# A change to a kernel

A Trainium2 kernel in raw Bass. Each change is traced through the code before it is run; then its result is given, and at the end why.

## The inputs

From the reference program:

~~~python
D_MODEL = 1024
BATCH = 1
SEQ = 256
DEPTH = 2
GRID_W = 64
HEAD_DIM = 128
ATTN_WIDTH = D_MODEL
N_HEADS = ATTN_WIDTH // HEAD_DIM
N_KV_HEADS = 2
GROUP = N_HEADS // N_KV_HEADS
KV_WIDTH = N_KV_HEADS * HEAD_DIM
Q_BLOCK = 128
ROPE_THETA = 10000.0
ROPE_HALF = HEAD_DIM // 2
POOL_WINDOWS = (2, 4, 8, 16)
N_POOL_GROUPS = 4
POOL_WIDTH = D_MODEL // 2
POOL_GROUP_DIM = POOL_WIDTH // N_POOL_GROUPS
IN_COLS = ATTN_WIDTH + 2 * KV_WIDTH + POOL_WIDTH + 2 * D_MODEL
N_PEER_HEADS = 8
PEER_QUERY_DIM = 512
SUBKEY_DIM = PEER_QUERY_DIM // 2
N_KEYS = 128
N_EXPERTS = N_KEYS * N_KEYS
PEER_TOPK = 16
TOKEN_BLOCK = 128
N_ADA = 6
EPS = 1e-6
DEPTH_2 = 4
N_MIXERS = 3
HEAD_DIM_2 = 64
ROT_DIM = HEAD_DIM_2 // 4
ROPE_THETA_2 = 500000.0
NORM_EPS = 1e-6
D_FF = 4 * D_MODEL
DIFF_HEADS = D_MODEL // (2 * HEAD_DIM_2)
DIFF_QK_WIDTH = DIFF_HEADS * 2 * HEAD_DIM_2
DIFF_V_DIM = 2 * HEAD_DIM_2
DIFF_IN = 2 * DIFF_QK_WIDTH + DIFF_HEADS * DIFF_V_DIM
DENSE_Q_BLOCK = 128
MOBA_TOPK = 3
def setup_inputs(seed=0):
    out = dict(first_inputs(seed))
    for name, value in second_inputs(seed + 1).items():
        if name != "x":
            out[name + "_2"] = value
    return out
def setup_inputs(seed=0):
    import zlib
    import numpy as np
    out = dict(_drawn_inputs(seed))
    spreads = {}
    factors = {'q_norm_w': 8.0,
     'k_norm_w': 8.0,
     'pool_scale': 2.972,
     'mlp_norm_g_2': 3.204,
     'diff_lam_q2_2': 4.059,
     'diff_subln_g_2': 3.852,
     'swa_b_in_2': 25.668,
     'swa_sinks_2': 18.377,
     'final_norm_g_2': 7.86}
    for name, (base, spread) in spreads.items():
        noise = np.random.default_rng([zlib.crc32(name.encode()), seed]).standard_normal(out[name].shape)
        drawn = base * np.exp(spread * noise) if base else spread * noise
        out[name] = __import__('jax').numpy.asarray(drawn.astype(out[name].dtype))
    for name, factor in factors.items():
        out[name] = (out[name] * factor).astype(out[name].dtype)
    return out
~~~

## The kernel

This version passes the check below. Parts that the changes do not touch are left out, as marked.

~~~python
from contextlib import ExitStack
import concourse.bass as bass
import numpy as np
from concourse import mybir
F32 = mybir.dt.float32
F32R = mybir.dt.float32r
I32 = mybir.dt.int32
U32 = mybir.dt.uint32
ALU = mybir.AluOpType
ACT = mybir.ActivationFunctionType
AX = mybir.AxisListType.X
P = 128
D = 1024
S = 256
NT = S // P
KC = D // P
UC = 512
RING = 4
RING2 = 2
NPC = 4
# ... lines 21 to 72 left out
        lo = np.clip(tok - w // 2, 0, S)
        hi = np.clip(tok + w // 2, 0, S)
        m = ((k >= lo[:, None]) & (k < hi[:, None])) / (hi - lo)[:, None].astype(np.float64) - np.eye(S)
        pools.append(m.T.reshape(NT, P, S))
    put("pool", np.stack(pools).astype(np.float32).transpose(2, 0, 1, 3))
    put("inv", np.broadcast_to((np.float32(500000.0) ** (-np.arange(0, ROT, 2, dtype=np.float32) / np.float32(ROT))).astype(np.float32), (P, 8)))
    put("iota", np.broadcast_to(np.arange(16, dtype=np.float32), (P, 16)))
    row = np.arange(P)
    put("m8", (row[:, None, None] % 8 == np.arange(8)[None, :, None]) & np.ones((1, 1, 16), bool))
    put("g16", row[:, None] // 8 == np.arange(16)[None, :])
    put("m32", np.arange(32)[None, None, :] == 8 * np.arange(4)[None, :, None] + row[:, None, None] // 16)
    return t
class Mixer:
    def __init__(self, nsub, join, width, vcol, kshare, vshare, nblk, scale, mask):
        self.nsub, self.join, self.width, self.vcol = nsub, join, width, vcol
        self.kshare, self.vshare, self.nblk, self.scale, self.mask = kshare, vshare, nblk, scale, mask
        self.nout = nsub // join
    def score_operands(self, s):
        if self.nsub == 8:
            return s, 8 + s // self.kshare, 0, 128
        c = s % 2
        return s // 2, 8 + s // self.kshare, 64 * c, 64 * c + 64
    def head_at(self, i, lag):
        d = i - self.join - lag
        return d // self.join if d >= 0 and d % self.join == 0 and d // self.join < self.nout else None
    def keys(self, t):
        return S if self.mask == "zero" else (t + 1) * P
    def blocks(self):
        return [(kt, t) for kt in range(NT) for t in range(NT) if kt * P < self.keys(t)]
    def v_at(self, o):
        c = self.vcol + self.width * (o // self.vshare)
        return c, c + self.width
GQA = Mixer(8, 1, 128, 1280, 4, 4, 10, 128.0 ** -0.5, "zero")
DIFF = Mixer(16, 2, 128, 2048, 2, 1, 16, 0.125, "causal")
MOBA = Mixer(16, 1, 64, 2048, 2, 1, 16, 0.125, "causal")
# ... lines 108 to 114 stand in the diff
        self.ring = ring
        self.unit = 0
        self.lin = 0
        self.tr = 0
        self.norm = 0
        self.xn = 0
        self.x = 0
        self.xh = 0
        self.sc = 0
        self.out = 0
        self.pn = 0
        self.slot = [0] * ring
    def next_slot(self):
        s = self.unit % self.ring
        self.unit += 1
        self.slot[s] += 1
        return s, 16 * self.slot[s]
FIRST_UNITS = ([(("ada", 4), 2), (("in", 1), 1), (("ada", 5), 3), (("in", 2), 0), (("ada", 6), 2),
                (("in", 3), 1), (("ada", 7), 3), (("in", 4), 0), (("in", 5), 1), (("ada", 8), 2), (("in", 6), 0),
                (("ada", 9), 3), (("in", 7), 1)])
# ... lines 135 to 140 stand in the diff
SUMS = [("ada", 4), ("ada", 5), ("ada", 6), ("ada", 7), ("ada", 8), ("ada", 9), ("mix", 0), ("mix", 1), ("mix", 2),
        ("ada", 10), ("ada", 11), ("mix", 3)]
SUM_AT = {u: q for q, u in enumerate(SUMS)}
def unit_table():
    at, n = {}, [0] * RING
    for u, slot in FIRST_UNITS + LATER_UNITS:
        n[slot] += 1
        at[u] = (slot, 16 * n[slot])
    return at
UNIT_AT = unit_table()
FIRST_ADA = [("ada", n) for n in range(4, 10)]
INS1 = ["x", "c", "ada_w", "ada_b", "norm_mix_w", "w_in", "q_norm_w", "k_norm_w", "w_attn_o",
        "pool_mix_w", "pool_scale", "w_pool_o", "w_out", "norm_ffn_w", "w_query", "sub_keys",
        "expert_u", "expert_v", "final_norm_w"]
INS2 = ["positions_2", "attn_norm_g_2", "mlp_norm_g_2", "diff_w_in_2", "diff_w_out_2",
        "diff_lam_q1_2", "diff_lam_k1_2", "diff_lam_q2_2", "diff_lam_k2_2", "diff_subln_g_2",
        "moba_w_in_2", "moba_w_out_2", "swa_w_in_2", "swa_b_in_2", "swa_sinks_2", "swa_w_out_2",
        "mlp_w_up_2", "mlp_w_down_2", "final_norm_g_2"]
def program(nc, T, out):
    with ExitStack() as ctx:
        def sb(name, shape, dt=F32):
            return ctx.enter_context(nc.sbuf_tensor(name, shape, dt))
        def sem(name):
            return ctx.enter_context(nc.semaphore(name))
        ctx.enter_context(nc.allow_non_contiguous_dma(reason="small parameter vectors"))
        const = sb("const", [P, CRES])
        def cst(name):
            lo, hi = COFF[name]
            return const[:, lo:hi]
        ident = cst("ident")
        x = sb("x_res", [P, NT, D])
        xn = sb("xn", [P, NT, D])
        xT_at = nc.sbuf_base
        xT = sb("xT", [P, KC, S])
        tokb_at = nc.sbuf_base
        tokb = sb("tokb", [P, NT, D])
# ... lines 177 to 273 left out
        def split_tensor(name, shape, at):
            return nc.alloc_sbuf_tensor_at(name, shape, F32R, offset=at)
# ... lines 276 to 316 left out
        tr_used = sem("transposes_copied")
# ... lines 318 to 324 left out
        qk_ready = sem("qk_ready")
# ... lines 326 to 393 left out
        cleared = [ld, sk_ld, mix_ld, [s_par, s_wide, s_poolw, x_ready, n_sq, n_rec, n_rstd,
                   xn_ready, tr_done, tr_used, lin_done, lin_used, p_tr, p_col, s_ada,
                   acc_ready, qk_ready, hn_sq, hn_rs, sc_done, sc_used, sm_max,
# ... lines 397 to 402 left out
        def wait_loop(eng, s, value, alone=False):
            eng.wait_ge(s, value)
            if alone and not isinstance(value, int):
                eng.sem_inc(waits_met, 1)
        def layer_end(eng, l):
            eng.sem_inc(arrive, 1)
# ... lines 409 to 411 left out
        def _(sp):
# ... lines 413 to 436 left out
            for l in range(DEPTH):
# ... lines 438 to 522 left out
                sp.sem_inc(go, 1)
            C = Counts(RING2)
            C.slot[0] = -1
            for i, m in enumerate(MIXERS2):
                slot = i // 3
                if m is DIFF:
# ... lines 529 to 557 left out
                with sp.Fori(0, 3) as r:
                    for k, src in enumerate((down[2 * r], up[2 * r + 2], down[2 * r + 1], up[2 * r + 3])):
                        wait_loop(sp, lo_ready, 16 * r + NPC * (u0 + k - RING2 + 1))
                        at = (u0 + k) % RING2
                        dst = ring[:, at, :, :].rearrange("p k n -> p (k n)")
                        sp.dma_start(dst.rearrange("p (k n) -> p k n", k=KC if k % 2 else 4), src).then_inc(ld[at], 16)
# ... lines 564 to 571 left out
        def _(pe):
            def tr_group(C, srcs):
                if C.tr >= 2:
                    pe.wait_ge(tr_used, C.tr - 1)
                for n, src in enumerate(srcs):
                    mm = pe.transpose(psT[:, C.tr % 2, n * P:(n + 1) * P], src, ident)
                mm.then_inc(tr_done, 1)
                C.tr += 1
# ... lines 580 to 597 left out
            def linear_by_k(C, lhs, kc, rhs, at):
# ... lines 599 to 601 left out
                for k in range(kc):
                    at(k)
# ... lines 604 to 608 left out
            def head_columns(C, b0, ready):
                pe.wait_ge(qk_ready, ready)
                for b in range(b0, b0 + 8, 2):
                    if b0:
                        pe.wait_ge(tr_used, C.tr - 3)
# ... lines 614 to 617 left out
                    C.tr += 1
            def swa_columns(C, b):
                for n in range(4):
                    blk, t = b + n // 2, n % 2
                    src = xn[:, t, (blk - 8) * P:(blk - 7) * P] if b == 8 else proj[:, t, blk * P:(blk + 1) * P]
                    mm = pe.transpose(swa_bank(b)[:, n * P:(n + 1) * P], src, ident)
                mm.then_inc(tr_done, 1)
                C.tr += 1
# ... lines 626 to 629 left out
            def first_linear(C, n, at):
# ... lines 631 to 633 left out
                for p in range(NPC):
                    at(p)
# ... lines 636 to 645 left out
            def gqa_columns(C, b, free=None):
                if free is not None:
                    pe.wait_ge(tr_used, free)
# ... lines 649 to 652 left out
                C.tr += 1
            def attention(C, m, v_piece=None, late=None, v_at=DENSE_AT):
                if v_piece is not None:
                    v_piece(0)
                pe.wait_ge(tr_used, C.tr)
                for i in range(m.nsub + 4):
                    if v_piece is not None and i in v_at:
                        v_piece(v_at[i])
                    if late is not None:
                        late(i)
                    if i < m.nsub:
                        g = C.sc + i
                        qb, kb, lo, hi = m.score_operands(i)
                        if g >= 2:
                            pe.wait_ge(sc_used, g - 1)
                        for t in range(NT):
                            n = m.keys(t)
                            mm = pe.matmul(psS[:, g % 2, t * S:t * S + n], qkT[lo:hi, qb, t * P:(t + 1) * P],
                                           qkT[lo:hi, kb, 0:n], start=True, stop=True)
                        mm.then_inc(sc_done, 1)
                    o = m.head_at(i, 2)
                    if o is not None:
                        g = C.out + o
                        pe.wait_ge(*((ex_done, C.sc + o + 1) if m.join == 1 else (pn_done, C.pn + o + 1)))
                        if g >= 2:
                            pe.wait_ge(pt_copied, g - 1)
                        for n, (kt, t) in enumerate(m.blocks()):
                            mm = pe.transpose(psT[:, g % 2, n * P:(n + 1) * P],
                                              pr[:, g % 2, t, kt * P:(kt + 1) * P], ident)
                        mm.then_inc(pt_done, 1)
                    o = m.head_at(i, 3)
                    if o is not None:
                        if v_piece is not None and o * m.width in (0, UC):
                            pe.wait_ge(lin_used, C.lin - (o == 0))
                        values(C, m, o)
                C.sc += m.nsub
                C.out += m.nout
                C.pn += m.nout if m.join == 2 else 0
            def values(C, m, o):
# ... lines 692 to 695 left out
                a, b = m.v_at(o)
# ... lines 697 to 728 left out
            with pe.Fori(0, DEPTH) as l:
# ... lines 730 to 732 left out
                C.tr = 0
                norm(C)
                def sums_in(n):
                    def at(p):
# ... lines 737 to 740 left out
                    return at
# ... lines 742 to 761 left out
                pe.wait_ge(qk_ready, 1)
# ... lines 763 to 765 left out
                for i in range(3):
                    gqa_columns(C, 2 + 2 * i, C.tr - 1 if i < 2 else None)
                pe.wait_ge(lin_used, C.lin)
                attention(C, GQA)
                pe.wait_ge(pt_copied, C.out)
                pe.wait_ge(pv_used, 4)
                tr0 = C.tr
# ... lines 773 to 777 left out
                def heads_at(k):
                    if k % 2 == 0:
                        pe.wait_ge(tr_used, tr0 + k // 2 + 1)
# ... lines 781 to 793 left out
                tr1 = C.tr
# ... lines 795 to 802 left out
                def rest_merged(k):
                    if k % 2 == 0:
                        pe.wait_ge(tr_used, tr1 + k // 2 + 1)
# ... lines 806 to 818 left out
                pe.wait_ge(tr_used, C.tr)
# ... lines 820 to 886 left out
                pe.sem_inc(v_free, NSET)
# ... lines 888 to 918 left out
            pe.wait_ge(p_col, 1)
            def row_groups(C, first, used=None):
                if used is None:
                    pe.wait_ge(x_ready, 1)
                else:
                    pe.wait_ge(lin_used, used)
                for k in range(2 * first, 2 * first + 4, 2):
                    tr_group(C, [x[:, t, (k + b) * P:(k + b + 1) * P] for b in range(2) for t in range(NT)])
            def linear2(cols, tr0=None, between=None):
                for p in range(NPC):
                    if tr0 is not None:
                        pe.wait_ge(tr_used, tr0 + p + 1)
                    linear_piece(cols, p)
                    if between is not None:
                        between(p)
            def linear_piece(cols, p):
                pair = 2 * (C.lin % 2)
                if p == 0 and C.lin >= 2:
                    pe.wait_ge(lin_used, C.lin - 1)
                pe.wait_ge(lo_ready, NPC * C.unit + p + 1)
                for t in range(NT):
                    for kk in range(2):
                        k = 2 * p + kk
                        tok = slice(t * P, (t + 1) * P)
                        w = [ws[:, p, q, kk * cols:(kk + 1) * cols] for q in range(2)]
                        mm = three(lin[:, pair + t, 0:cols], (xh[:, k, tok], xl[:, k, tok]), w,
                                   k == 0, k == KC - 1)
                mm.then_inc(pc_used, 1)
                if p == NPC - 1:
                    C.next_slot()
                    C.lin += 1
            for i, m in enumerate(MIXERS2):
                if i == 0:
                    row_groups(C, 0)
                tr0, lin0 = C.tr - 2, C.lin
                def second_half(p):
# ... lines 955 to 965 stand in the diff
                    linear2(UC)
                    pe.wait_ge(qk_ready, QK_BASE[i] + 1)
                    swa_columns(C, 8)
                    linear2(256)
# ... lines 970 to 976 stand in the diff
                        linear2(UC)
                    head_columns(C, 0, QK_BASE[i] + 1)
                    linear2(UC)
                    head_columns(C, 8, QK_BASE[i] + 2)
                    attention(C, m, lambda p: linear_piece(UC, p), v_at=SPREAD_AT if m is DIFF else DENSE_AT)
                pe.wait_ge(pt_copied, C.out)
                pe.wait_ge(pv_used, C.out)
                pe.wait_ge(tok_ready, i + 1)
                tr1 = C.tr
                def head_group(g):
                    tr_group(C, [tokb[:, t, (2 * g + b) * P:(2 * g + b + 1) * P] for b in range(2) for t in range(NT)])
                def later_heads(p):
                    if p < 2:
                        head_group(2 + p)
                head_group(0)
                head_group(1)
                linear2(UC, tr1, later_heads)
                lin1 = C.lin
                def first_half(p):
                    if p == 1:
                        row_groups(C, 0, lin1)
                linear2(UC, None, first_half)
                tr2 = C.tr - 2
                ub = i * 8
                def up(n, b, q0):
                    if not (isinstance(n, int) and n + ub < 2):
                        wait_loop(pe, rl_done, n + (ub - 1))
                    for p in range(NPC):
                        wait_loop(pe, lo_ready, q0 + (p + 1))
                        for k in range(KC):
                            w = [ws[:, p, q, k * P:(k + 1) * P] for q in range(2)]
                            mm = three((psS, psT)[b][:, p // 2, (p % 2) * S:(p % 2 + 1) * S], w,
                                       (xh[:, k, :], xl[:, k, :]), k == 0, k == KC - 1)
                        mm.then_inc(pc_used, 1)
                def first_up(q0):
                    if ub:
                        pe.wait_ge(rl_done, ub - 1)
                    for kh in range(2):
                        for p in range(NPC):
                            if kh == 0:
                                pe.wait_ge(lo_ready, q0 + p + 1)
                            if p == 0:
                                pe.wait_ge(tr_used, tr2 + 2 + 2 * kh)
# ... lines 1020 to 1068 left out
        def _(act):
# ... lines 1070 to 1092 left out
            def attention(C, m, beside=None):
                for i in range(m.nsub + 2):
                    if beside is not None:
                        beside(i)
                    if m.head_at(i, 1) is not None:
                        g = C.out + m.head_at(i, 1)
                        act.wait_ge(pt_done, g + 1)
                        if g >= 2:
                            act.wait_ge(pv_done, g - 1)
                        n = P * len(m.blocks())
                        act.activation(pT[:, g % 2, :, :].rearrange("p a s -> p (a s)")[:, 0:n], psT[:, g % 2, 0:n],
                                       ACT.Copy).then_inc(pt_copied, 1)
                    if i < m.nsub:
                        g = C.sc + i
                        act.wait_ge(*((sm_max, i + 1) if m is SWA else (sc_used, g + 1)))
                        o = C.out + i // m.join
                        if m.join == 1:
                            if o >= 2:
                                act.wait_ge(pt_done, o - 1)
                        elif i >= 4:
                            act.wait_ge(pn_done, C.pn + i // 2 - 1)
                        for t in range(NT):
                            if m.join == 1:
                                to = pr[:, g % 2, t, 0:m.keys(t)]
                            else:
                                to = pair_exp(i, t)[:, 0:m.keys(t)]
                            low = (st[:, 12 + 2 * (g % 2) + t:13 + 2 * (g % 2) + t] if m is SWA else smax[:, g % 2, t:t + 1])
                            a = act.activation(to, sm[:, g % 2, t, 0:m.keys(t)], ACT.Exp, bias=low, scale=-1.0,
                                               accum_out=esum[:, i, t:t + 1])
                        if m is SWA:
                            a = act.activation(esink[:, i, :], st[:, 12 + 2 * (g % 2):14 + 2 * (g % 2)],
                                               ACT.Exp, bias=sinks[:, i:i + 1])
                        a.then_inc(ex_done, 1)
                C.sc += m.nsub
                C.out += m.nout
                C.pn += m.nout if m.join == 2 else 0
# ... lines 1129 to 1131 left out
            with act.Fori(0, DEPTH) as l:
# ... lines 1133 to 1136 left out
                def first_high(n, p):
# ... lines 1138 to 1144 left out
                    act.activation(part(p, 0, "flat", D), raw_unit(slot)[:, p * D:(p + 1) * D], ACT.Copy).then_inc(hi_ready, 1)
# ... lines 1146 to 1181 left out
                attention(C, GQA)
                act.activation(st[:, 11:12], cst("iota")[:, 0:1], ACT.Sqrt)
                C.x += 1
                act.wait_ge(tr_used, 4 + 5 + 4 + 4)
# ... lines 1186 to 1205 left out
                act.wait_ge(tr_used, 6 * KC // 2 + 1)
# ... lines 1207 to 1245 left out
            def high_at(slot, landed, q0, kind, w, first=False, pieces=range(NPC)):
                if pieces[0] == 0:
                    wait_loop(act, *((in0_ld, 16 * DEPTH + 16) if isinstance(landed, int) and landed == 0 else (ld[slot], landed)))
                for p in pieces:
                    if not first:
                        wait_loop(act, pc_used, q0 + (p + 1 - NPC))
                    act.activation(part(p, 0, kind, w), raw_piece(slot, p, kind, w), ACT.Copy).then_inc(hi_ready, 1)
            def high(kind="flat", w=D):
                q0 = NPC * C.unit
                slot, landed = C.next_slot()
                high_at(slot, landed, q0, kind, w, first=(q0 == 0))
            def high_with_xT(C, gains, kind="flat", w=D):
                q0 = NPC * C.unit
                slot, landed = C.next_slot()
                high_at(slot, landed, q0, kind, w, first=(q0 == 0), pieces=range(0, 2))
                xT_high(C, gains, 0, 4)
                high_at(slot, landed, q0, kind, w, first=(q0 == 0), pieces=range(2, NPC))
                xT_high(C, gains, 4, KC)
            def xT_high(C, gains, k0=0, k1=KC):
                for k in range(k0, k1, 2):
                    act.wait_ge(tr_done, C.tr + 1)
                    if gains is None:
                        a = act.activation(xh[:, k:k + 2, :].rearrange("p k s -> p (k s)"), psT[:, C.tr % 2, :], ACT.Copy)
                    else:
                        for b in range(2):
                            a = act.activation(xh[:, k + b, :], psT[:, C.tr % 2, b * S:(b + 1) * S], ACT.Copy,
                                               scale=gains[:, k + b:k + b + 1])
                    a.then_inc(xh_ready, 1)
                    C.tr += 1
            for i, m in enumerate(MIXERS2):
                if m is DIFF:
                    act.wait_ge(lam_x, 3 * (i // 3) + 1)
                    act.activation(st[:, 8:10], st[:, 6:8], ACT.Exp).then_inc(lam_x, 1)
                n_in, widths = (4, [2 * cols for _, cols in SWA_UNITS]) if m is SWA else (6, [D] * 6)
                high_with_xT(C, pcol[:, 8 * i:8 * i + 8], w=widths[0])
                row_squares(C)
                row_rstd(C, i)
                def projected(n, done):
                    act.wait_ge(pc_used, done)
                    pair = 2 * (C.lin % 2)
                    for t in range(NT):
                        a = act.activation(proj[:, t, n * UC:(n + 1) * UC], lin[:, pair + t, :], ACT.Copy, scale=st[:, 4 + t:5 + t])
                    a.then_inc(lin_used, 1)
                    C.lin += 1
                C.tr += m.nblk // 2
                for n in range(1, n_in):
                    high(w=widths[n])
                    if m is not SWA:
                        projected(n - 1, NPC * (C.unit - 1))
                if m is SWA:
                    C.lin += n_in
                v_done = NPC * C.unit
                o_slot, o_landed = C.next_slot()
# ... lines 1299 to 1307 stand in the diff
                if m is DIFF:
                    act.activation(st[:, 62:63], cst("iota")[:, 1:2], ACT.Sqrt)
                    act.wait_ge(hn_sq, i // 3 + 1)
                    act.activation(st[:, 44:60], st[:, 24:40], ACT.Sqrt).then_inc(hn_rs, 1)
                xT_high(C, None if m is not DIFF else pcol[:, 64 + 8 * (i // 3):72 + 8 * (i // 3)])
                high()
                C.x += 1
                C.lin += 2
                high_with_xT(C, pcol[:, 32 + 8 * i:40 + 8 * i], "block")
                row_squares(C)
                ub = i * 8
                def relu(n, b):
                    wait_loop(act, pc_used, (2 * n - 1) * NPC + (q + NPC) if not isinstance(n, int) else q + (NPC if n == 0 else 2 * n * NPC))
                    if not (isinstance(n, int) and n + ub < 2):
                        wait_loop(act, a_done, n + (ub - 1))
                    act.activation(rl(b), (psS, psT)[b][:, :, :].rearrange("p b n -> p (b n)"), ACT.Relu).then_inc(rl_done, 1)
                def act_high(n, b):
                    wait_loop(act, sq_done, n + (ub + 1))
                    act.activation(a_s[:, b, 0, :], rl(b), ACT.Copy).then_inc(ahi_done, 1)
                q = NPC * (C.unit - 1)
                high("block")
                relu(0, 0)
                act_high(0, 0)
                s2 = C.next_slot()
                s3 = C.next_slot()
                with act.Fori(0, 3) as r:
                    for b in range(2):
                        n = 2 * r + (b + 1)
                        landed = 32 * r + 16 * b
                        q0 = 16 * r + (q + (2 + 2 * b) * NPC)
                        high_at(s2[0], landed + s2[1], q0, "flat", D)
                        relu(n, 1 - b)
                        high_at(s3[0], landed + s3[1], q0 + NPC, "block", D)
                        act_high(n, 1 - b)
                for _ in range(10):
                    C.next_slot()
# ... lines 1344 to 1347 left out
                high_at(slot, landed, q0, "flat", D, pieces=range(0, 2))
                act_high(7, 1)
                high_at(slot, landed, q0, "flat", D, pieces=range(2, NPC))
# ... lines 1351 to 1356 left out
        def _(dve):
# ... lines 1358 to 1368 left out
            def norm(C, gain_row=None):
# ... lines 1370 to 1373 left out
                dve.sem_inc(n_rec, 1)
# ... lines 1375 to 1384 left out
            def row_stats(C):
# ... lines 1386 to 1388 left out
                dve.sem_inc(n_rec, 1)
                C.norm += 1
            def tr_copy(C, dst, scale=None, shift=None, bank=None):
                dve.wait_ge(tr_done, C.tr + 1)
                for b in range(2):
                    src = (psT[:, C.tr % 2, :] if bank is None else bank)[:, b * S:(b + 1) * S]
# ... lines 1395 to 1400 left out
                ins.then_inc(tr_used, 1)
                C.tr += 1
# ... lines 1403 to 1407 left out
            def residual_unit(C, gates, n):
# ... lines 1409 to 1417 left out
                if n == 1:
                    dve.wait_ge(lin_used, C.lin)
                    dve.sem_inc(x_ready, 1)
                    C.x += 1
            def low_at(slot, q0, kind, w, pieces=range(NPC)):
                for p in pieces:
# ... lines 1424 to 1426 left out
            def low(C, kind="flat", w=D):
# ... lines 1428 to 1430 left out
            def residual_half(C, n, ready, row_scale=None):
# ... lines 1432 to 1442 left out
                if n == 1:
                    dve.wait_ge(lin_used, C.lin)
                    dve.sem_inc(x_ready, 1)
                    C.x += 1
            def low_with_xT(C, gains, second_half, early, kind="flat", w=D):
# ... lines 1448 to 1456 left out
            def xT_low(C, gains, k0=0, k1=KC):
                for k in range(k0, k1, 2):
                    C.xh += 1
                    dve.wait_ge(xh_ready, C.xh)
                    if gains is None:
                        ins = dve.tensor_tensor(xl[:, k:k + 2, :].rearrange("p k s -> p (k s)"), psT[:, C.tr % 2, :],
                                                xh[:, k:k + 2, :].rearrange("p k s -> p (k s)").bitcast(F32), ALU.subtract)
                    else:
                        for b in range(2):
                            ins = dve.scalar_tensor_tensor(out=xl[:, k + b, :], in0=psT[:, C.tr % 2, b * S:(b + 1) * S],
                                                           scalar=gains[:, k + b:k + b + 1], in1=xh[:, k + b, :].bitcast(F32),
                                                           op0=ALU.mult, op1=ALU.subtract)
                    ins.then_inc(tr_used, 1)
                    C.tr += 1
# ... lines 1471 to 1475 left out
            def swa_columns(C, m, b):
                tr_copy(C, lambda c: qkT[:, b + c, :], None if b == 8 else (lambda c: m.scale), bank=swa_bank(b))
            def attention(C, m, after=None, beside=None):
                for i in range(m.nsub + 4):
                    if beside is not None:
                        beside(i)
                    if i < m.nsub:
                        g = C.sc + i
                        dve.wait_ge(sc_done, g + 1)
                        if g >= 2:
                            dve.wait_ge(ex_done, g - 1)
                        for t in range(NT):
                            n = m.keys(t)
                            mask = cst(m.mask)[:, t * S:t * S + n]
                            ins = dve.tensor_tensor_reduce(sm[:, g % 2, t, 0:n], psS[:, g % 2, t * S:t * S + n], mask, -1.0, 3e38,
                                                           ALU.add, ALU.min, smax[:, g % 2, t:t + 1])
                        if m is SWA:
                            ins.then_inc(sc_used, 1)
                            dve.wait_ge(sc_used, g + 1)
                            ins = dve.tensor_scalar(st[:, 12 + 2 * (g % 2):14 + 2 * (g % 2)], smax[:, g % 2, :], nsink[:, i:i + 1], None, ALU.min)
                            ins.then_inc(sm_max, 1)
                        else:
                            ins.then_inc(sc_used, 1)
                    if m.join == 1 and i % 2 == 1 and 3 <= i <= m.nsub + 1:
                        shares(C, m, i - 3)
                    if m.head_at(i, 3) is not None:
                        heads(C, m, m.head_at(i, 3))
                    if m.join == 2 and i % 2 == 0 and 2 <= i <= m.nsub:
                        probs(C, m, i // 2 - 1)
                    if after is not None and i >= m.nsub:
                        after(i - m.nsub)
                C.sc += m.nsub
                C.out += m.nout
                C.pn += m.nout if m.join == 2 else 0
            def head_squares(o):
# ... lines 1511 to 1514 left out
                link(ins) if o == DIFF.nout - 1 else mark(ins)
            def heads(C, m, o):
                g = C.out + o
                if m is DIFF and o:
# ... lines 1519 to 1541 left out
            def first_low(n, p):
                slot = UNIT_AT["in", n][0] if n else 0
                dve.wait_ge(hi_ready, NPC * n + p + 1)
                dve.tensor_tensor(part(p, 1, "flat", D), raw_unit(slot)[:, p * D:(p + 1) * D], part(p, 0, "flat", D).bitcast(F32),
                                  ALU.subtract).then_inc(lo_ready, 1)
            def first_xT(C, g):
                dve.wait_ge(tr_done, C.tr + 1)
                for b in range(2):
                    k = 2 * g + b
                    ins = dve.tensor_scalar(xT_full(g)[:, b, :], psT[:, C.tr % 2, b * S:(b + 1) * S], aff[:, 0, k:k + 1],
                                            modc[:, k:k + 1], ALU.mult, ALU.add)
                ins.then_inc(tr_used, 1)
                C.tr += 1
                dve.wait_ge(tr_used, C.tr)
                dve.sem_inc(xf_ready, 1)
# ... lines 1557 to 1607 left out
            dve.sem_inc(x_done, 2)
            with dve.Fori(0, DEPTH) as l:
# ... lines 1610 to 1641 left out
                dve.sem_inc(hn_sq, 1)
# ... lines 1643 to 1645 left out
                dve.sem_inc(gate_read, 1)
                lows(5, 0)
                dve.wait_ge(hn_rs, 1)
                nh = NQ1 + NKV1
                def head_gains(t):
                    for h in range(nh):
# ... lines 1652 to 1656 left out
                def rotate(t, r):
                    v = proj[:, t, 0:nh * P].rearrange("p (h r e f) -> p h r e f", r=2, e=2, f=32)
                    w = nh * 32
                    x1, x2 = v[:, :, r, 0, :], v[:, :, r, 1, :]
                    co = cst("cos")[:, t * 64 + r * 32:t * 64 + (r + 1) * 32].rearrange("p (a f) -> p a f", a=1).to_broadcast([P, nh, 32])
                    si = cst("sin")[:, t * 64 + r * 32:t * 64 + (r + 1) * 32].rearrange("p (a f) -> p a f", a=1).to_broadcast([P, nh, 32])
# ... lines 1663 to 1679 left out
                dve.sem_inc(qk_ready, 1)
# ... lines 1681 to 1690 left out
                attention(C, GQA)
# ... lines 1692 to 1729 left out
                dve.sem_inc(u_free, GB)
# ... lines 1731 to 1739 left out
                def topk_part(h, j, t, part):
                    cb = NT * j + t
                    restart_chain()
                    if t == 0 and part == 0:
                        wait_loop(dve, ps_done, h + 1)
                        link(dve.tensor_copy(topb[:, :, 0, :], psS[:, 1, :].rearrange("p (a n) -> p a n", n=NKEY)))
                        dve.sem_inc(ps_used, 1)
# ... lines 1747 to 1776 left out
                    dve.sem_inc(idx_ready, 1)
# ... lines 1778 to 1845 left out
                    dots(PH - 1, 1, t, ahead=(t == 0), ranked=False)
                    stationaries(PH - 1, 1, t)
                restart_chain()
                link(dve.tensor_scalar(base_f[:, :], base_f[:, :], float(NEXP), None, ALU.add))
                dve.wait_ge(s_rows, 96)
                link(dve.tensor_copy(posf[:, :], posi[:, :]))
                for t in range(NT):
                    ins = dve.tensor_scalar(ang[:, 0, t, :], cst("inv"), posf[:, t:t + 1], None, ALU.mult)
                link(ins)
                TWO_PI = 2.0 * np.pi
                c1 = 6.28125
                c2 = float(np.array(np.array([TWO_PI - c1], np.float32).view(np.uint32) & np.uint32(0xFFFFF000)).view(np.float32)[0])
                c3 = float(np.float32(TWO_PI - c1 - c2))
                ROUND = 12582912.0
                for q, quarter in ((0, 0.25), (1, 0.0)):
                    a, k, r = ang[:, 0, :, :], ang[:, 1, :, :], ang[:, 4 + q, :, :]
                    link(dve.tensor_scalar(k, a, 1.0 / TWO_PI, quarter, ALU.mult, ALU.add))
                    link(dve.tensor_scalar(k, k, ROUND, None, ALU.add))
                    link(dve.tensor_scalar(k, k, -ROUND, None, ALU.add))
                    link(dve.scalar_tensor_tensor(out=r, in0=k, scalar=-c1, in1=a, op0=ALU.mult, op1=ALU.add))
                    link(dve.scalar_tensor_tensor(out=r, in0=k, scalar=-c2, in1=r, op0=ALU.mult, op1=ALU.add))
                    link(dve.scalar_tensor_tensor(out=r, in0=k, scalar=-c3, in1=r, op0=ALU.mult, op1=ALU.add))
                    if quarter:
                        link(dve.tensor_scalar(r, r, float(np.pi / 2), None, ALU.add))
                    link(dve.tensor_scalar(r, r, 3.1415925, -3.1415925, ALU.min, ALU.max))
                dve.sem_inc(rope_arg, 1)
                for t in range(NT):
                    if t == 0:
                        dve.wait_ge(v_free, NSET * 2 * PH)
                    else:
                        dve.sem_inc(arrive, 1)
                        wait_loop(dve, last_sum, l + 1)
                    for n in range(2):
                        tmp = xn[:, t, n * UC:(n + 1) * UC]
                        xs = x[:, t, n * UC:(n + 1) * UC]
                        link(dve.tensor_tensor(tmp, lin[:, 2 * n + t, :], rowb[:, 1, n * UC:(n + 1) * UC], ALU.mult))
# ... lines 1882 to 1889 stand in the diff
                    si = cs2[:, 1, t, :].rearrange("p (a f) -> p a f", a=1).to_broadcast([P, nh, 8])
                    tt = [rope_t[:, q, 0:nh * 8].rearrange("p (h f) -> p h f", f=8) for q in range(4)]
                    dve.tensor_tensor(tt[0], x1, co, ALU.mult)
                    dve.tensor_tensor(tt[1], x2, si, ALU.mult)
                    dve.tensor_tensor(tt[2], x2, co, ALU.mult)
                    link(dve.tensor_tensor(tt[3], x1, si, ALU.mult))
                    dve.tensor_tensor(x1, tt[0], tt[1], ALU.subtract)
                    link(dve.tensor_tensor(x2, tt[2], tt[3], ALU.add))
            C = Counts(RING2)
            C.slot[0] = -1
            restart_chain()
            dve.wait_ge(p_tr, 1)
            dve.tensor_copy(pcol[:, 0:80], psT[:, 0, 0:80]).then_inc(p_col, 1)
            dve.wait_ge(s_fin, 16)
            norm(C, (expert_gain, x))
            dve.sem_inc(x_ready, 1)
            C.xn = 0
            C.x = 1
            link(dve.tensor_scalar(nsink, sinks[:, :], -1.0, None, ALU.mult))
            dve.wait_ge(rope_cs, DEPTH)
            for i, m in enumerate(MIXERS2):
                slot = i // 3
                if m is DIFF:
                    dve.wait_ge(lam_e, 64 * (slot + 1))
                    for q in range(2):
                        link(dve.tensor_tensor_reduce(lamv[:, 2 * q, :], lamv[:, 2 * q, :], lamv[:, 2 * q + 1, :], 1.0, 0.0,
                                                      ALU.mult, ALU.add, st[:, 6 + q:7 + q]))
                    dve.sem_inc(lam_x, 1)
                    dve.wait_ge(lam_x, 3 * slot + 2)
                    link(dve.tensor_tensor(st[:, 60:61], st[:, 9:10], st[:, 8:9], ALU.subtract))
                    link(dve.tensor_scalar(st[:, 60:61], st[:, 60:61], -LAM_INIT[i], None, ALU.add))
                    dve.sem_inc(lam_x, 1)
                    gain = pcol[:, 64 + 8 * slot:72 + 8 * slot]
                    link(dve.tensor_scalar(gain, gain, 1.0 - LAM_INIT[i], None, ALU.mult))
                done = NPC * C.unit
                low_with_xT(C, pcol[:, 8 * i:8 * i + 8],
# ... lines 1926 to 1928 left out
                if m is SWA:
                    dve.wait_ge(s_late, 32)
                    dve.wait_ge(n_rstd, i + 2)
                    def projected(n, done):
# ... lines 1933 to 1939 left out
                        dve.sem_inc(lin_used, 1)
                        C.lin += 1
                    low(C, w=D)
                    projected(0, NPC * (C.unit - 1))
                    rope2(16, 2)
                    for t in range(NT):
                        k3 = proj[:, t, D:D + 2 * HD2].rearrange("p (h d) -> p h d", d=HD2)
                        d3 = xn[:, t, 0:2 * P].rearrange("p (h r d) -> p h r d", r=2, d=HD2)
                        dve.tensor_copy(d3[:, :, 0, :], k3)
                        ins = dve.tensor_copy(d3[:, :, 1, :], k3)
                    link(ins)
                    dve.sem_inc(qk_ready, 1)
                    low(C, w=UC)
                    projected(1, NPC * (C.unit - 1))
                    rope2(0, 8)
                    dve.sem_inc(qk_ready, 1)
                    swa_columns(C, m, 8)
                    low(C, w=UC)
                    projected(2, NPC * (C.unit - 1))
                    swa_columns(C, m, 0)
                    swa_columns(C, m, 2)
                else:
                    for n in range(3):
                        low(C)
                    dve.wait_ge(lin_used, C.lin + 2)
                    rope2(0, 16)
                    dve.sem_inc(qk_ready, 1)
                    low(C)
                    head_columns(C, m, 0)
                    dve.wait_ge(lin_used, C.lin + 4)
                    rope2(16, 16)
                    dve.sem_inc(qk_ready, 1)
                    low(C)
                    head_columns(C, m, 8)
                    C.lin += 6
                q0 = NPC * C.unit
                o_slot, _ = C.next_slot()
                def after(n):
# ... lines 1978 to 1989 stand in the diff
                if m is DIFF:
                    head_squares(m.nout - 1)
                    link(dve.tensor_scalar(st[:, 24:40], st[:, 24:40], 1.0 / P, EPS, ALU.mult, ALU.add))
                    link(dve.reciprocal(st[:, 24:40], st[:, 24:40]))
                    dve.sem_inc(hn_sq, 1)
                    dve.wait_ge(hn_rs, slot + 1)
                    for t in range(NT):
                        rows = tokb[:, t, :].rearrange("p (h d) -> p h d", d=P)
                        rstd = st[:, 44 + 8 * t:52 + 8 * t].rearrange("p (h d) -> p h d", d=1).to_broadcast([P, 8, P])
                        ins = dve.tensor_tensor(rows, rows, rstd, ALU.mult)
                    link(ins)
                dve.sem_inc(tok_ready, 1)
                xT_low(C, None if m is not DIFF else pcol[:, 64 + 8 * slot:72 + 8 * slot])
                low(C)
                u = C.unit
                residual_half(C, 0, (pc_used, NPC * (u - 1)))
                low_with_xT(C, pcol[:, 32 + 8 * i:40 + 8 * i], lambda: residual_half(C, 1, (pc_used, NPC * u)), 3, "block")
                row_stats(C)
                ub = i * 8
                def square(n, b):
                    wait_loop(dve, rl_done, n + (ub + 1))
                    dve.tensor_tensor(rl(b), rl(b), rl(b), ALU.mult).then_inc(sq_done, 1)
                def act_low(n, b):
                    wait_loop(dve, ahi_done, n + (ub + 1))
                    dve.tensor_tensor(a_s[:, b, 1, :], rl(b), a_s[:, b, 0, :].bitcast(F32), ALU.subtract).then_inc(a_done, 1)
                q = NPC * (C.unit - 1)
                low(C, "block")
                square(0, 0)
                act_low(0, 0)
                s2 = C.next_slot()
                s3 = C.next_slot()
                with dve.Fori(0, 3) as r:
                    for b in range(2):
                        n = 2 * r + (b + 1)
                        q0 = 16 * r + (q + (2 + 2 * b) * NPC)
                        low_at(s2[0], q0, "flat", D)
# ... lines 2026 to 2034 left out
                low_at(s7, q0, "flat", D, range(0, 2))
                act_low(7, 1)
                low_at(s7, q0, "flat", D, range(2, NPC))
# ... lines 2038 to 2044 left out
            dve.sem_inc(xn_ready, 2)
        @block.gpsimd
        def _(pool):
            table = {"u": T["expert_u"].rearrange("l e d -> (l e) d"), "v": T["expert_v"].rearrange("l e d -> (l e) d")}
            with pool.Fori(0, DEPTH) as l:
                for n in range(8):
                    slot = UNIT_AT["in", n][0] if n else 0
                    pool.wait_ge(hi_ready, NPC * n + NPC)
                    pool.tensor_tensor(part(3, 1, "flat", D), raw_unit(slot)[:, 3 * D:4 * D], part(3, 0, "flat", D).bitcast(F32),
# ... lines 2054 to 2115 left out
~~~

## The check

Each version is built for the chip and then run in the instruction-level simulator with its race detector on. The run must end, and the outputs must be finite and agree with the reference within bounds. A version can fail by a data race, a semaphore race, a deadlock, NaN or inf, wrong values, a read of memory that it has not written, or a refusal by the build. The simulator fills memory that was never written with NaN and refuses most reads of bytes that still belong to an earlier tile. The race detector takes semaphore waits and drains, with what follows from them, as order. Queue order serves between TensorE's matmuls and transposes, except in the row-tile case below; on another engine it does not order a compute instruction's write after an earlier compute instruction's read, whatever the distance. It also counts as data races, when nothing orders them, two engines on one PSUM bank and 32-partition quadrant, reads included; two matmuls from different row tiles of one tiling mode into one bank and quadrant; and two Pool instructions in which different Q7 cores both read or both write the same 16 partitions, the cores being counted from each operand's start partition. A wait on an engine's compute instruction covers its earlier compute instructions. Most reads of SBUF or PSUM bytes last written under another tensor's name are refused, padding included.

## Change 1, to the kernel above

~~~diff
--- before.py
+++ after.py
@@ -108,7 +108,7 @@
 SWA = Mixer(16, 1, 64, 1152, 8, 8, 10, 0.125, "band")
 MIXERS2 = [DIFF, MOBA, SWA, DIFF]
 SPLIT_HEADS = (DIFF, MOBA)
-QK_BASE = [0, 2, 4, 7]
+QK_BASE = [0, 2, 4, 8]
 LAM_INIT = [0.8 - 0.6 * float(np.exp(-0.3 * i)) for i in range(DEPTH2)]
 class Counts:
     def __init__(self, ring=RING):
@@ -135,6 +135,8 @@
 LATER_UNITS = [(("o", 0), 0), (("o", 1), 1), (("w", 0), 2), (("w", 1), 3), (("ada", 10), 0), (("ada", 11), 1)]
 NMIX = 4
 DENSE_AT = {2: 1, 3: 2, 4: 3}
+SOON_AT = {1: 1, 2: 2, 3: 3}
+SWA_HIGH_AT = {13: 0, 15: 1, 17: 2, 18: 3}
 SPREAD_AT = {3: 1, 6: 2, 9: 3}
 O_HIGH_AT = {5: 0, 7: 1, 9: 2, 12: 3}
 QBASE = 5, 6
@@ -955,11 +957,16 @@
                     if p == 0:
                         row_groups(C, 2, lin0 if i else None)
                 def late_queries(i):
-                    if i == 8:
+                    if i == 6:
                         pe.wait_ge(lin_used, C.lin)
                         pe.wait_ge(qk_ready, QK_BASE[2] + 3)
                         swa_columns(C, 4)
+                    if i == 8:
+                        pe.wait_ge(tr_used, C.tr)
+                    if i == 10:
+                        pe.wait_ge(qk_ready, QK_BASE[2] + 4)
                         swa_columns(C, 6)
+                    if i == 12:
                         pe.wait_ge(tr_used, C.tr)
                 if m is SWA:
                     linear2(256, tr0, second_half)
@@ -970,7 +977,7 @@
                     pe.wait_ge(qk_ready, QK_BASE[i] + 2)
                     swa_columns(C, 0)
                     swa_columns(C, 2)
-                    attention(C, m, lambda p: linear_piece(256, p), late_queries)
+                    attention(C, m, lambda p: linear_piece(256, p), late_queries, v_at=SOON_AT)
                 else:
                     linear2(UC, tr0, second_half)
                     for n in range(1, 4):
@@ -1299,9 +1306,10 @@
                 def beside(i):
                     if i == (11 if m is DIFF else 4) and m is not SWA:
                         projected(5, v_done)
-                    if m is DIFF:
-                        if i in O_HIGH_AT:
-                            high_at(o_slot, o_landed, v_done, "flat", D, pieces=range(O_HIGH_AT[i], O_HIGH_AT[i] + 1))
+                    if m is not MOBA:
+                        at = O_HIGH_AT if m is DIFF else SWA_HIGH_AT
+                        if i in at:
+                            high_at(o_slot, o_landed, v_done, "flat", D, pieces=range(at[i], at[i] + 1))
                     elif 5 <= i < 5 + NPC:
                         high_at(o_slot, o_landed, v_done, "flat", D, pieces=range(i - 5, i - 4))
                 attention(C, m, beside)
@@ -1882,8 +1890,8 @@
                         link(dve.tensor_tensor(xs, xs, tmp, ALU.add))
                     dve.sem_inc(x_done, 1)
                 wait_loop(dve, go, l + 1)
-            def rope2(h0, nh):
-                for t in range(NT):
+            def rope2(h0, nh, tiles=range(NT)):
+                for t in tiles:
                     v = proj[:, t, h0 * HD2:(h0 + nh) * HD2].rearrange("p (h d) -> p h d", d=HD2)
                     x1, x2 = v[:, :, 0:8], v[:, :, 8:16]
                     co = cs2[:, 0, t, :].rearrange("p (a f) -> p a f", a=1).to_broadcast([P, nh, 8])
@@ -1978,12 +1986,19 @@
                     if n < 3:
                         low_at(o_slot, q0, "flat", D, range(n, n + 1 + (n == 2)))
                 def beside(n):
+                    if n in (1, 2):
+                        rope2(8, 4, range(n - 1, n))
+                    if n == 2:
+                        dve.sem_inc(qk_ready, 1)
                     if n == 5:
                         projected(3, q0)
-                        rope2(8, 8)
+                    if n == 7:
+                        swa_columns(C, m, 4)
+                    if n in (8, 9):
+                        rope2(12, 4, range(n - 8, n - 7))
+                    if n == 9:
                         dve.sem_inc(qk_ready, 1)
-                    if n == 8:
-                        swa_columns(C, m, 4)
+                    if n == 11:
                         swa_columns(C, m, 6)
                 attention(C, m, after, beside if m is SWA else None)
                 dve.wait_ge(pv_used, C.out)
~~~

### Trace

1. The hunks in order.
   - `QK_BASE[3]` goes from 7 to 8 (waits on `qk_ready`).
   - `SOON_AT` and `SWA_HIGH_AT` are new tables.
   - PE `late_queries` spreads its work over i = 6, 8, 10, 12 (`lin_used`, `qk_ready`, `tr_used`, `swa_bank(4)`, `swa_bank(6)`).
   - PE attention for SWA takes `v_at=SOON_AT` (pieces of linear unit 3).
   - ScalarE `beside` moves the SWA high parts of the output weight unit from i = 5..8 to the keys of `SWA_HIGH_AT` (`hi_ready`, `pc_used`, ring slot `o_slot`).
   - `rope2` gains `tiles`.
   - VectorE `beside` splits the query rotation into heads 8–11 (n = 1, 2) and heads 12–15 (n = 8, 9), and the column copies into n = 7 and n = 11.

2. Count of `qk_ready`. DIFF and MOBA give two each, so SWA starts at 4. SWA increments after `rope2(16, 2)` (5), after `rope2(0, 8)` (6), at n = 2 (7) and at n = 9 (8). PE waits for 5, 6, `QK_BASE[2] + 3` = 7 and `QK_BASE[2] + 4` = 8. The last DIFF then waits for `QK_BASE[3] + 1` = 9. The new base agrees.

3. Does the early rotation read heads that exist by then? The SWA linears are 256, 512, 256 and 256 columns wide. Keys and values are unit 0, heads 0–7 unit 1, heads 8–11 unit 2 and heads 12–15 unit 3. `projected(2, ...)` stands before the attention, so `rope2(8, 4, ...)` at n = 1 and 2 has columns 512:768 of `proj`. `projected(3, q0)` at n = 5 precedes `rope2(12, 4, ...)` at n = 8 and 9, which uses columns 768:1024. The call for n = 1 is `range(0, 1)` and for n = 2 `range(1, 2)`; n = 8 and 9 give the same two tiles. Both tiles are covered. Inside `rope2`, `link` follows the fourth product and the last sum. The body of `link` is left out, but `rope2(16, 2)` runs directly behind `projected(0, ...)` in the passing text and needs the same ordering. PE's `swa_columns` 0 and 2 read columns 0:512 only, which the early rotation does not write.

4. PE pieces. `SOON_AT` gives piece 0 before the loop, then pieces 1, 2, 3 at i = 1, 2, 3. `C.lin` rises at i = 3. At i = 4 head 0 gets `wait_ge(lin_used, C.lin - 1)`, the same value as before, since piece 3 formerly came at i = 4 ahead of `values`. The low parts of unit 3 are made by the third `low(C, w=UC)`, before the VectorE attention, so no piece waits on an attention step.

5. Can PE and VectorE block each other on the query columns?
   - PE i = 6 needs `lin_used` (VectorE n = 5) and `qk_ready` 7 (n = 2). VectorE reaches n = 5 after score 4, already issued.
   - VectorE n = 7 needs `tr_done` from PE i = 6, and completion of its iteration 6, which takes score 6 and head 2. PE gives both in i = 6.
   - PE i = 8 needs the copies of n = 7. Head 8 reads `qkT` block 4, which they fill.
   - PE i = 10 needs `qk_ready` 8 from n = 9, which needs score 8 and head 4, both from PE i = 8.
   - PE i = 12 needs the copies of n = 11, after score 10 and head 6, both from PE i = 10. Head 12 reads block 6.

   No cycle here.

6. PSUM under the transposes. The body of `swa_bank` is left out, so its banks cannot be read. What shows is that both groups still follow `pe.wait_ge(lin_used, C.lin)`, and `late(12)` waits for all copies before `values` of o = 8 (`head_at(12, 3)` = 8). The old code had its `tr_used` wait at i = 8, also ahead of o = 8. The printed lines show no new overlap.

7. ScalarE schedule for SWA. `SWA_HIGH_AT = {13: 0, 15: 1, 17: 2, 18: 3}`. The function that calls `beside(i)` is ScalarE's `attention`, whose loop is `for i in range(m.nsub + 2)`. For SWA `nsub` is 16, so i runs 0..17.
   - i = 0: no key.
   - i = 13: piece 0, `hi_ready` reaches v_done + 1.
   - i = 15: piece 1, v_done + 2.
   - i = 17, the last trip: piece 2, v_done + 3.
   - i = 18: is there such a trip? PE and VectorE loop over `range(m.nsub + 4)`, ending at 19, but ScalarE does not.

   Piece 3 is therefore never issued. For comparison, `O_HIGH_AT` ends at 12 and the MOBA branch at 8, both within 0..17.

8. Is piece 3 made elsewhere? The hunk prints the code through `attention(C, m, beside)`, and the next line is `if m is DIFF:`. SWA goes straight to `xT_high(C, None)` and then `high()`, which takes the next unit. Nothing makes up the missing increment.

9. What VectorE asks for. `after(n)` runs at i >= 16. n = 0 gives `range(0, 1)` and n = 1 gives `range(1, 2)`. n = 2, at i = 18, gives `range(2, 4)`, that is pieces 2 and 3. The wait inside `low_at` is left out; its sibling `first_low` shows the form `dve.wait_ge(hi_ready, NPC * n + p + 1)`, and the subtraction needs the high part. For piece 3 that is q0 + 4, with q0 = NPC * C.unit = v_done. ScalarE has given q0 + 3.

10. Can ScalarE move on and supply the increment by a later unit?
    - ScalarE stands in `xT_high` at `act.wait_ge(tr_done, C.tr + 1)`. Its `C.tr` was raised by `nblk // 2` = 5, equal to the five SWA groups (8, 0, 2, 4, 6), so the next increment must be `head_group(0)`.
    - PE issues `head_group(0)` only after `pe.wait_ge(tok_ready, i + 1)`.
    - VectorE gives `tok_ready` only after its attention, and it stands at i = 18 waiting for `hi_ready`.

    The later `high()` comes after `xT_high`, so the cycle closes: VectorE waits for ScalarE, ScalarE for PE, PE for VectorE. It does not depend on timing.

11. Weighing. The rotation split, the `qk_ready` counts and the query column handshake hold on the printed lines. The fault met first, and certain on every schedule, is the key 18 in `SWA_HIGH_AT`, outside ScalarE's 18 trips, which leaves `hi_ready` one short in layer i = 2. The only unseen link is the wait in `low_at`, whose form the sibling code strongly suggests. The forecast is that the run stops in the SWA layer with the three engines waiting on one another.

Verdict before the run: it deadlocks (chance of passing: 3 in 100).

### Result

The version deadlocked.

~~~text
DeadlockException: Deadlock detected!
simulate(): machine quiescent with 11 timeline(s) still parked — deadlock:
  Core 0: DVE waits for ACT, ACT waits for PE, PE waits for DVE.
  The program has branches, so an instruction said to be still to come may never run.
  Core 0: DVE is stuck at I-13133 (TensorTensor, kernel.py:1433): piece_high_ready (Sem189) is 211 and must be >= 212. ACT I-9046 (Activation, kernel.py:1259) would add 1, but comes 5 instructions after I-9037, where ACT is stuck; 99 more instructions would add to it.
  Core 0: ACT is stuck at I-9037 (Activation, kernel.py:1275): transposed (Sem122) is 49 and must be >= 50. PE I-5533 (Matmult, kernel.py:579) would add 1, but comes 4 instructions after I-5529, where PE is stuck; 27 more instructions would add to it.
  Core 0: PE is stuck at I-5529 (EventSemaphore, just before kernel.py:579): heads_copied (Sem142) is 39 and must be >= 40. DVE I-13135 (TensorTensor, kernel.py:1531) would add 1, but
~~~

## Trying a fix

Step 7 found it: key 18 is unreachable, so `hi_ready` (211) lacks step 9's fourth piece (212). One correction to step 10: PE likely waits at `pv_used`, 39 of 40 (8 + 16 + 16 heads), before `tok_ready`; head 15 follows at i = 19. The message is cut.

~~~diff
--- before.py
+++ after.py
@@ -137,5 +137,5 @@
 DENSE_AT = {2: 1, 3: 2, 4: 3}
 SOON_AT = {1: 1, 2: 2, 3: 3}
-SWA_HIGH_AT = {13: 0, 15: 1, 17: 2, 18: 3}
+SWA_HIGH_AT = {13: 0, 15: 1, 16: 2, 17: 3}
 SPREAD_AT = {3: 1, 6: 2, 9: 3}
 O_HIGH_AT = {5: 0, 7: 1, 9: 2, 12: 3}
~~~

Trips 13, 15, 16 and 17 exist in ScalarE's loop, so all four pieces are issued in order before VectorE's i = 18 needs the last. Their `pc_used` waits concern pieces PE issues by i = 3, so no new cycle appears. The last DIFF's `qk_ready` count agrees with base 8. What remains is a race hidden behind the stop, chiefly in `swa_bank` or the helper bodies left out; the printed waits make that unlikely. Chance of passing: 88 in 100.

The patched version passed the check.

The pass confirms that the lost piece was the fault: issuing pieces 2 and 3 on trips that ScalarE makes cures it and adds no wait beyond the piece's own. Each of the two only moves one trip earlier, to trips 16 and 17; the rest of the change stays. The other tables' printed keys fit their loops. The run tests the hunks together, and proves none alone; the patched version was not run on a chip.

## Why change 1 failed

A table entry takes effect only on a trip that the reading loop makes. The rule comes from the code: `for i in range(m.nsub + 2)`. Before the change the SWA pieces came from `elif 5 <= i < 5 + NPC`, trips 5 to 8, all inside that range.

A chip would hang too; the Trainium skill's page on debugging hangs lists unsatisfiable semaphore waits as a cause (not run on one).

The trace in hindsight. Step 7 decided it by setting key 18 against 18 trips; steps 9 and 10 carried it to the cycle. Step 4 is false: "made by the third `low(C, w=UC)`". SWA has only two such calls, and unit 3 is the second, behind `low_with_xT` and `low(C, w=D)`. Step 10 holds as written: `head_group(0)` does stand behind the `tok_ready` wait, and the `pv_used` wait at which PE was held comes just before it. Step 9 inferred the left-out wait in `low_at` from `first_low`; the message bears it out. Step 6 rested on the left-out `swa_bank`, and step 3 on the left-out `link`; the patched version, which keeps both arrangements, settles these for the check.

To carry over. When a table keyed by loop index reschedules work, compare every key with the trip count of the loop that reads it on that engine; here ScalarE runs `m.nsub + 2` trips while PE and VectorE run `m.nsub + 4`.
